# A change to a kernel

A Trainium2 kernel in Tile. Each change is traced through the code before it is run; then its result is given, and at the end why.

## The inputs

From the reference program:

~~~python
D_MODEL = 1024
BATCH = 1
SEQ = 1024
DEPTH = 1
GRID_W = 64
CTX_LEN = 256
D_SSM = D_MODEL // 2
SSM_GROUP_CH = 16
SSM_GROUPS = D_SSM // SSM_GROUP_CH
SSM_STATE = 64
D_POOL = D_MODEL // 2
POOL_WINDOWS = (2, 4, 8, 16)
POOL_GROUP_CH = D_POOL // len(POOL_WINDOWS)
FFN_HIDDEN = ((8 * D_MODEL // 3 + 255) // 256) * 256
RMS_EPS = 1e-6
DT_MIN = 1e-3
DT_MAX = 1e-1
kernel_name = "hybrid_s5_pool_prefix_dit_block"
_drawn_inputs = setup_inputs
def setup_inputs(seed: int = 0) -> dict:
    key = jax.random.key(seed)
    ks = jax.random.split(key, 28)
    f32 = jnp.float32
    def nrm(k, shape, scale):
        return jax.random.normal(k, shape, f32) * scale
    G, P, CH = SSM_GROUPS, SSM_STATE, SSM_GROUP_CH
    n_idx = jnp.arange(P, dtype=f32)
    return {
        "x": nrm(ks[0], (BATCH, SEQ, D_MODEL), 1.0),
        "c": nrm(ks[1], (BATCH, D_MODEL), 1.0),
        "ctx": nrm(ks[2], (BATCH, CTX_LEN, D_MODEL), 1.0),
        "c_ctx": nrm(ks[3], (D_MODEL,), 1.0),
        "w_mod": nrm(ks[4], (DEPTH, D_MODEL, 6 * D_MODEL), 0.5 * D_MODEL ** -0.5),
        "b_mod": nrm(ks[5], (DEPTH, 6 * D_MODEL), 0.01),
        "norm1_g": 1.0 + nrm(ks[6], (DEPTH, D_MODEL), 0.05),
        "norm2_g": 1.0 + nrm(ks[7], (DEPTH, D_MODEL), 0.05),
        "w_in": nrm(ks[8], (DEPTH, D_MODEL, D_SSM + D_POOL + 2 * D_MODEL), D_MODEL ** -0.5),
        "s5_a_re": -0.5 + nrm(ks[9], (DEPTH, 2, G, P), 0.01),
        "s5_a_im": math.pi * n_idx + nrm(ks[10], (DEPTH, 2, G, P), 0.01),
        "s5_log_dt": jax.random.uniform(ks[11], (DEPTH, 2, G), f32, math.log(DT_MIN), math.log(DT_MAX)),
        "s5_b_re": nrm(ks[12], (DEPTH, 2, G, P, CH), (2 * CH) ** -0.5),
        "s5_b_im": nrm(ks[13], (DEPTH, 2, G, P, CH), (2 * CH) ** -0.5),
        "s5_c_re": nrm(ks[14], (DEPTH, 2, G, CH, P), (2 * P) ** -0.5),
        "s5_c_im": nrm(ks[15], (DEPTH, 2, G, CH, P), (2 * P) ** -0.5),
        "s5_d": nrm(ks[16], (DEPTH, D_SSM), 0.5),
        "w_glu": nrm(ks[17], (DEPTH, D_SSM, D_SSM), D_SSM ** -0.5),
        "b_glu": nrm(ks[18], (DEPTH, D_SSM), 0.01),
        "pool_w": nrm(ks[19], (DEPTH, len(POOL_WINDOWS), POOL_GROUP_CH, POOL_GROUP_CH), POOL_GROUP_CH ** -0.5),
        "pool_scale": 1.0 + nrm(ks[20], (DEPTH, D_POOL), 0.1),
        "w_branch_a": nrm(ks[21], (DEPTH, D_SSM, D_MODEL), D_SSM ** -0.5),
        "w_branch_b": nrm(ks[22], (DEPTH, D_POOL, D_MODEL), D_POOL ** -0.5),
        "w_out": nrm(ks[23], (DEPTH, D_MODEL, D_MODEL), D_MODEL ** -0.5),
        "w_ffn_in": nrm(ks[24], (DEPTH, D_MODEL, 2 * FFN_HIDDEN), D_MODEL ** -0.5),
        "w_ffn_out": nrm(ks[25], (DEPTH, FFN_HIDDEN, D_MODEL), FFN_HIDDEN ** -0.5),
        "final_norm_g": 1.0 + nrm(ks[26], (D_MODEL,), 0.05),
    }
def setup_inputs(seed=0):
    import zlib
    import numpy as np
    out = dict(_drawn_inputs(seed))
    spreads = {}
    factors = {'ctx': 64.0,
     'c_ctx': 64.0,
     'b_mod': 5.765,
     'norm1_g': 6.41,
     'norm2_g': 3.575,
     's5_a_re': 64.0,
     's5_a_im': 64.0,
     's5_log_dt': 64.0,
     's5_b_re': 64.0,
     's5_b_im': 64.0,
     's5_c_re': 64.0,
     's5_c_im': 64.0,
     'w_glu': 8.0,
     'b_glu': 64.0,
     'pool_scale': 3.741}
    for name, (base, spread) in spreads.items():
        noise = np.random.default_rng([zlib.crc32(name.encode()), seed]).standard_normal(out[name].shape)
        drawn = base * np.exp(spread * noise) if base else spread * noise
        out[name] = __import__('jax').numpy.asarray(drawn.astype(out[name].dtype))
    for name, factor in factors.items():
        out[name] = (out[name] * factor).astype(out[name].dtype)
    return out
~~~

## The kernel

This version passes the check below. Parts that the changes do not touch are left out, as marked.

~~~python
import math
from collections import deque
from contextlib import ExitStack
import numpy as np
import concourse.bass as bass
import concourse.tile as tile
from concourse import mybir
from concourse.masks import make_identity
F32 = mybir.dt.float32
F32R = mybir.dt.float32r
I32 = mybir.dt.int32
AF = mybir.ActivationFunctionType
OP = mybir.AluOpType
# ... lines 14 to 19 left out
def half_pi_parts():
    parts, rest = [], math.pi / 2
    for _ in range(4):
        e = math.floor(math.log2(abs(rest)))
        q = 2.0 ** (e - 9)
        p = round(rest / q) * q
        parts.append(p)
        rest -= p
# ... lines 28 to 34 left out
class Weights:
# ... lines 36 to 55 left out
    def prep(self):
# ... lines 57 to 69 left out
        nc.scalar.activation(hi, src, AF.Copy)
# ... lines 71 to 82 left out
class Kernel:
# ... lines 84 to 90 left out
    def pool(self, name, side="left", bufs=1, space=None):
        kw = {"space": space} if space is not None else {"side": side, "reuse_waits": "tile"}
        return self.tc.tile_pool(name=name, bufs=bufs, **kw)
    def tmp(self):
        return self.const.tile([128, 512], F32, name="tmp", bufs=3)
    def raw(self):
        return self.wp.tile([128, 2048], F32, name="raw", bufs=2)
    def wt(self):
        return self.wp.tile([128, 1024], F32R, name="wt", bufs=5)
# ... lines 100 to 109 left out
    def rstd(self, pool, ss, n, tag, bufs=1):
        nc = self.nc
        new = lambda x: pool.tile([128, n], F32, name=tag + x, bufs=bufs)
        v, w, y, t = new("v"), new("w"), new("y"), new("t")
        nc.vector.tensor_scalar(v, ss, 1.0 / D, EPS, op0=OP.mult, op1=OP.add)
        nc.vector.tensor_scalar(w, ss, -0.5 / D, -0.5 * EPS, op0=OP.mult, op1=OP.add)
        nc.vector.tensor_scalar(y.bitcast(I32), v.bitcast(I32), -0.5, 1597463007.0,
                                op0=OP.mult, op1=OP.add)
        for _ in range(3):
            if n == 1:
                nc.vector.scalar_tensor_tensor(t, y, w, y, op0=OP.mult, op1=OP.mult)
            else:
                nc.vector.tensor_tensor(t, y, y, op=OP.mult)
                nc.vector.tensor_tensor(t, t, w, op=OP.mult)
            nc.vector.scalar_tensor_tensor(y, t, 1.5, y, op0=OP.add, op1=OP.mult)
        return y
# ... lines 126 to 130 left out
    def run(self):
# ... lines 132 to 134 left out
        self.ps = es.enter_context(self.pool("ps", bufs=8, space=bass.MemoryType.PSUM))
# ... lines 136 to 193 left out
        self.bp = es.enter_context(self.pool("bpool", side="right"))
# ... lines 195 to 224 left out
        at = 0
# ... lines 226 to 231 left out
    def constants(self):
        nc, const = self.nc, self.const
        self.ident = const.tile([128, 128], F32, name="ident")
        make_identity(nc, self.ident)
# ... lines 236 to 244 left out
    def warm_up(self):
        nc = self.nc
        p = self.psum()
        for i in range(12):
            nc.tensor.matmul(p[:, :128], self.ident, self.ident, start=True, stop=True)
        nc.scalar.activation(self.cols[:, 0:1], self.sgn, AF.Silu)
    def columns(self, i):
        nc, rows = self.nc, self.rows[i]
        n, at = rows.shape[0], (0, 16, 72)[i]
        p = self.psum()
        nc.tensor.transpose(p[:, :n], rows, self.ident[:n, :n])
# ... lines 256 to 261 left out
        if i == 2:
            nc.tensor.transpose(p[:16, 96:128], self.drow, self.ident[:32, :32])
# ... lines 264 to 278 left out
    def modulate(self, p, w, m, z, dst):
        nc = self.nc
        tmp = self.tmp()
        nc.scalar.activation(tmp[:, :w], p[:, :w], AF.Identity, scale=m[:, 2 + z:3 + z], bias=m[:, z:z + 1])
        nc.vector.tensor_copy(dst[0], tmp[:, :w])
        nc.gpsimd.tensor_tensor(dst[1], tmp[:, :w], dst[0].bitcast(F32), op=OP.subtract)
    def startup(self, hs):
# ... lines 286 to 295 left out
        def load_mod_part(kp, s, k0=0, n=8):
            if k0 == 0:
                wm[kp, s] = (ep.tile([128, 8, 256], F32, name=f"wm{kp}{s}") if kp < 2 else
                             sp.tile([128, 8, 256], F32, name="wm", bufs=2))
# ... lines 300 to 306 left out
        def load_slab(k):
            w = sp.tile([128, 384], F32, name="slab", bufs=3)
            nc.sync.dma_start(w, self.w_in[0, k * 128:k * 128 + 128, 512:896])
            slab_raw[k] = w
        def split_slab(k):
            t = self.wt()
            hi, lo = t[:, 0:384], t[:, 384:768]
            nc.scalar.activation(hi, slab_raw[k], AF.Copy)
# ... lines 315 to 320 left out
        def scales(t0, n):
            r = self.rstd(sp, ss[:, t0:t0 + n], n, f"r{t0}")
# ... lines 323 to 326 left out
        def mod_rows(kp):
            rows[kp] = sp.tile([2, 2, 256], F32, name="mrow", bufs=2)
            p = self.psum()
            for s in range(2):
                for k in range(8):
                    nc.tensor.matmul(p[:2, s * 256:s * 256 + 256], self.cols[:, k:k + 9:8], wm[kp, s][:, k],
                                     start=(k == 0 and s == 0), stop=(k == 7), skip_group_check=True)
            nc.vector.tensor_copy(rows[kp].rearrange("z s m -> z (s m)"), p[:2])
        def mod_cols(kts):
            p = self.psum()
            for kt in kts:
                for s in range(2):
                    c = (kt % 2) * 128
                    nc.tensor.transpose(p[:, (kt % 2) * 4 + 2 * s:(kt % 2) * 4 + 2 * s + 2],
                                        rows[kt // 2][:, s, c:c + 128], self.ident[:2, :2])
            for kt in kts:
                m, o = self.mods[:, kt], (kt % 2) * 4
                nc.vector.tensor_scalar(m[:, 0:2], p[:, o:o + 2], self.cols[:, 16 + kt:17 + kt], None, op0=OP.add)
                nc.vector.tensor_scalar(m[:, 2:4], p[:, o + 2:o + 4], self.cols[:, 24 + kt:25 + kt],
                                        self.cols[:, 64 + kt:65 + kt], op0=OP.add, op1=OP.mult)
        def trans(kt, hh):
            p = self.psum()
            for i in range(4):
                nc.tensor.transpose(p[:, i * 128:i * 128 + 128], x3[:, 4 * hh + i, kt * 128:kt * 128 + 128], self.ident)
            dst = [a[:, kt, hh * 512:hh * 512 + 512] for a in self.h]
            self.modulate(p, 512, self.mods[:, kt], 0, dst)
        def mm(kt, q):
            wh, wl = slabs[kt]
            a = tuple(x[:, kt, q * 512:q * 512 + 512] for x in self.h)
            for j in range(3):
                c = slice(j * 128, j * 128 + 128)
                self.mm3([self.ub[j][q]], wh[:, c], wl[:, c], [a], kt == 0, kt == 7)
# ... lines 359 to 404 left out
        trans(0, 0)
        trans(1, 0)
        squares(7)
        scales(4, 4)
        trans(2, 0)
# ... lines 410 to 417 left out
        trans(3, 0)
# ... lines 419 to 421 left out
        trans(0, 1)
        self.drain(6)
        mm(2, 0)
        trans(1, 1)
        self.drain(6)
        mm(3, 0)
        trans(2, 1)
# ... lines 429 to 431 left out
        trans(3, 1)
# ... lines 433 to 435 left out
        trans(4, 0)
# ... lines 437 to 440 left out
        trans(4, 1)
# ... lines 442 to 444 left out
        trans(5, 0)
# ... lines 446 to 451 left out
        trans(5, 1)
# ... lines 453 to 455 left out
        trans(6, 0)
        trans(6, 1)
# ... lines 458 to 462 left out
        trans(7, 0)
        trans(7, 1)
# ... lines 465 to 479 left out
    def scale_ctx(self, sp):
# ... lines 481 to 487 left out
        r = self.rstd(sp, ss[:, 0], 2, "rc")
        for t in range(2):
            nc.vector.tensor_scalar(self.xc[:, t], self.xc[:, t], r[:, t:t + 1], None, op0=OP.mult)
    def input_proj(self):
# ... lines 492 to 515 left out
        for kt in range(8):
            if kt == 2:
                self.mm_ub(7, 0)
            if kt == 5:
# ... lines 520 to 523 left out
            for t in range(2):
                nc.tensor.transpose(p[:, t * 128:t * 128 + 128], self.xc[:, t, kt * 128:kt * 128 + 128], self.ident)
            self.modulate(p, 256, self.mods[:, kt], 1, [b[:, kt] for b in hc])
            if kt >= 5:
# ... lines 528 to 539 left out
        for m in range(4):
            ps = self.proj(hc, side)
            ut = ut if m == 0 else new_ut()
            for q in range(2):
                nc.scalar.activation(ut[:, 4 - 4 * q:8 - 4 * q, 0:128][:, ::-1],
                                     ps[q].rearrange("p (t n) -> p t n", t=4), AF.Copy)
            nc.scalar.activation(ut[:, :, 128:160][:, ::-1], ps[2][:, :256].rearrange("p (t n) -> p t n", t=8), AF.Copy)
# ... lines 547 to 563 left out
    def pool_diff(self, ep, j):
# ... lines 565 to 568 left out
        up = ep.tile([128, 80, 16], F32, name="up", bufs=2)
# ... lines 570 to 576 left out
        while True:
            a, b = (1, 0) if width == 2 else (width // 4, width // 4)
            s = ep.tile([128, 80, 16], F32, name="s", bufs=3)
# ... lines 580 to 589 left out
        dn = ep.tile([128, 80, 16], F32, name="s", bufs=3)[:, 0:64].rearrange("p (t i) b -> p t i b", t=8)
# ... lines 591 to 603 left out
    def s5_trans_a(self):
        nc, par = self.nc, self.bpar
        p = self.psum()
        for i in range(3):
            nc.tensor.transpose(p[:, i * 64:i * 64 + 64], self.nat[:, i].rearrange("q s p -> q (s p)"),
                                self.ident[:64, :64])
# ... lines 610 to 626 left out
    def s5_trans_b(self, kind, hf):
# ... lines 628 to 630 left out
        for c in range(8):
            nc.tensor.transpose(p[:, c * 64:c * 64 + 64], self.nats[kind][hf * 8 + c], self.ident[:64, :64])
        v = p.rearrange("p (c q) -> p q c", c=8)
        if kind == "c":
            nc.scalar.activation(own, v, AF.Copy, scale=self.nsgn)
        else:
            nc.scalar.activation(own, v, AF.Copy)
        nc.scalar.activation(exc[0:64], v[64:128], AF.Copy)
        nc.scalar.activation(exc[64:128], v[0:64], AF.Copy)
# ... lines 640 to 650 left out
    def s5_discretize_a(self):
# ... lines 652 to 666 left out
        def ts(a, s1, op0, s2=None, op1=None, o=None):
            o = new() if o is None else o
            if op1 is None:
                V.tensor_scalar(o, a, s1, None, op0=op0)
            else:
                V.tensor_scalar(o, a, s1, s2, op0=op0, op1=op1)
# ... lines 673 to 697 left out
        are, aim, ldt = (self.aparam[:, i] for i in range(3))
# ... lines 699 to 786 left out
    def build_e(self, sp):
        nc = self.nc
        sh = [128, 4, 16, 8]
        before = None
        for i in range(17):
# ... lines 792 to 803 left out
            if before:
                e, dst = before
                p = self.psum()
                for g in range(4):
                    nc.tensor.transpose(p[:, g * 128:g * 128 + 128], e[:, g].rearrange("p c t -> p (c t)"), self.ident)
                et = sp.tile([128, 960], F32, name="out", bufs=2)[:, :512]
                nc.scalar.activation(et, p, AF.Copy)
# ... lines 811 to 814 left out
    def ef_tiles(self, sp):
        return sp.tile([128, 576], F32, name="ef", bufs=4), sp.tile([128, 576], F32, name="eft", bufs=2)
    def build_f(self, sp):
        nc = self.nc
        sh = [128, 4, 9, 16]
        before, ends = None, None
        kb = {}
        def end(u):
            dg = sp.tile([16, 16, 4], F32, name="dg")
            nc.vector.tensor_tensor(dg, self.ident[:16, :16, None].to_broadcast([16, 16, 4]),
# ... lines 825 to 829 left out
        for i in range(18):
            u, d = i // 2, 1 - i % 2
            if i < 16:
                if d == 1:
                    kb[u] = sp.tile([128, 960], F32, name="out", bufs=2)[:16].rearrange("c (n g) -> c n g", g=4)
# ... lines 835 to 847 left out
            if before:
# ... lines 849 to 853 left out
                for g in range(4):
                    nc.tensor.matmul(p[:16, g * 128:g * 128 + 128], self.own_exc["b"][:, 0][:, bd * 32 + bu * 4 + g],
                                     f[:, g, bd:bd + 8].rearrange("p s c -> p (s c)"),
                                     start=True, stop=True, skip_group_check=True)
                v = p[:16].rearrange("p (g n) -> p n g", g=4)
                if bd == 1:
                    nc.scalar.activation(kb[bu][:, 0:128], v, AF.Copy)
                else:
                    nc.scalar.activation(kb[bu][:, 128:240], v[:, 16:128], AF.Copy)
# ... lines 863 to 866 left out
    def chunk_states(self, es):
# ... lines 868 to 871 left out
        def load_u(m, q=nc.sync):
            U[m] = ep.tile([128, 8, 160], F32, name="U", bufs=3)
            q.dma_start(U[m], self.uT[m].rearrange("(g c) t n -> (c t) g n", g=8))
        def load_e(m, d, q=nc.sync):
            ET[m, d] = ep.tile([128, 8, 128], F32, name="ET", bufs=4)
# ... lines 877 to 887 left out
        for m in range(4):
            for d in range(2):
                for g0, n in ((0, 3), (3, 3), (6, 2)):
                    p = self.psum()
                    for i in range(n):
                        nc.tensor.matmul(p[:, i * 160:i * 160 + 160], ET[m, d][:, g0 + i], U[m][:, g0 + i],
                                         start=True, stop=True, skip_group_check=True)
                    pv = p[:, :n * 160].rearrange("p (g n) -> p g n", g=n)
                    v = V[d][:, 1 - d:9 - d, m * 8 + g0:m * 8 + g0 + n].rearrange("p i g b -> p g i b")
                    nc.scalar.activation(v[:, :, :, 0:16], pv[:, :, 0:128].rearrange("p g (i b) -> p g i b", b=16),
                                         AF.Copy)
                    nc.scalar.activation(v[:, :, :, 16:20], pv[:, :, 128:160].rearrange("p g (i b) -> p g i b", b=4),
                                         AF.Copy)
# ... lines 901 to 905 left out
    def scan_steps(self):
# ... lines 907 to 919 left out
        def swap(d, src, n):
            A.activation(sw[d][0:64, :, :n], src[64:128], AF.Copy)
            A.activation(sw[d][64:128, :, :n], src[0:64], AF.Copy)
# ... lines 923 to 935 left out
        X = work[:, 0:4].rearrange("p (z i) (s q) -> p z (i s) q", z=2, q=64)
        tot = [V[0][:, 8], V[1][:, 0]]
        for lo, first, n in ((16, 0, 4), (0, 4, 15)):
# ... lines 939 to 942 left out
            A.activation(X[0:64, 1, first:first + n], X[64:128, 0, first:first + n], AF.Copy)
            A.activation(X[64:128, 1, first:first + n], X[0:64, 0, first:first + n], AF.Copy)
# ... lines 945 to 955 left out
        for d in range(2):
            x, xs = (X[:, z, 3:19, d * 32:d * 32 + 32].rearrange("p b g -> p g b") for z in range(2))
            A.activation(T[d], x if d == 0 else x[:, :, ::-1], AF.Copy)
            Ts.append(xs if d == 0 else xs[:, :, ::-1])
# ... lines 960 to 972 left out
    def f_loads(self, fp, m):
        nc = self.nc
        Fw = fp.tile([128, 2, 8, 128], F32, name="Fw", bufs=2)
        nc.sync.dma_start(Fw, self.Fd[m])
        M = fp.tile([128, 2, 128, 4], F32, name="M", bufs=2)
        nc.sync.dma_start(M.rearrange("p u n g -> p (u n g)"), self.Md[m].rearrange("c t u w -> (c t) (u w)"))
        U = fp.tile([128, 8, 128], F32, name="U2", bufs=2)
        nc.sync.dma_start(U, self.uT[m].rearrange("(g c) t n -> (c t) g n", g=8)[:, :, 0:128])
        return Fw, M, U
    def f_phase(self, fp, m, loads):
# ... lines 983 to 985 left out
        for hf in range(2):
            p = self.psum()
            for i in range(4):
                g = hf * 4 + i
                o = p[:, i * 128:i * 128 + 128]
                nc.tensor.matmul(o, M[:, hf, :, i], U[:, g], start=True, stop=False, skip_group_check=True)
                for d in range(2):
                    nc.tensor.matmul(o, Fw[:, d, g], self.V[d][:, d:d + 8, m * 8 + g, 0:16],
                                     start=False, stop=(d == 1), skip_group_check=True)
# ... lines 995 to 999 left out
    def at1(self, dt=F32R):
        return self.ap1.tile([128, 512], dt, name="a1", bufs=36)
    def at2(self, dt=F32R):
        return self.ap2.tile([128, 512], dt, name="a2", bufs=32)
    def ld(self, src=None):
        t = self.bp.tile([128, 512], F32, name="ld", bufs=7)
# ... lines 1006 to 1008 left out
    def split_a(self, src, new, eng=None, sub=None):
        hi, lo = new(), new()
        if eng:
            eng.tensor_copy(hi, src)
        else:
            self.nc.scalar.activation(hi, src, AF.Copy)
        (sub or self.nc.gpsimd).tensor_tensor(lo, src, hi.bitcast(F32), op=OP.subtract)
        return hi, lo
    def mod_sections(self, todo, work=None, sums=None):
        nc = self.nc
        w, acc, at = {}, {}, [0]
# ... lines 1020 to 1026 left out
        def finish(h):
# ... lines 1028 to 1032 left out
            for j in range(4):
                nc.tensor.matmul(p[:, j:j + 1], a[:, j * 128:j * 128 + 128], self.ones[:, 0:1],
                                 start=(j == 0), stop=True, skip_group_check=True)
# ... lines 1036 to 1046 left out
        def steps():
            for i in range(ahead):
                load(i)
            for i in range(n):
# ... lines 1051 to 1053 left out
                if k == 0:
                    a = self.at1(F32) if work is None else sums[:, h]
# ... lines 1056 to 1068 left out
    def late_gates(self):
# ... lines 1070 to 1072 left out
        def tiles():
# ... lines 1074 to 1079 left out
            for i, (kind, j, q, _) in enumerate(srcs):
                if i + 3 < len(srcs):
                    got.append(self.ld(srcs[i + 3][3]))
                (ds if kind == "d" else ys).setdefault(j, []).append(
                    self.split_a(got[i], self.at1, nc.vector, nc.vector if i % 2 else None))
                yield
        def pool_mm(j):
# ... lines 1087 to 1089 left out
            for q in range(2):
                t = self.tmp()
                nc.vector.tensor_scalar(t, ps[q], self.cols[:, 80 + j:81 + j], None, op0=OP.mult)
                row.append(self.split_a(t, self.at1, nc.vector))
            self.yb.append(row)
        tiles = tiles()
# ... lines 1096 to 1111 left out
    def branch(self, acts, left, side=None):
        wh, wl = self.W8.take(min(2, left))
        ps = [self.psum() for _ in range(2)]
        for k in range(4):
            self.mm3(ps, wh[:, k], wl[:, k], acts[k], k == 0, k == 3)
            if side:
                next(side, None)
        return ps
    def branches(self):
        nc = self.nc
        ya = []
        for m in range(4):
            ps = self.branch(self.ys, 2, self.sections)
            if m == 3:
                self.flush_sections()
            ts = []
            for q in range(2):
                t, u = self.ld(), self.ld()
                nc.scalar.activation(t, ps[q], AF.Sigmoid, bias=self.cols[:, 84 + m:85 + m])
                hi, lo = self.ys[m][q]
                nc.vector.tensor_tensor(u, hi.bitcast(F32), lo.bitcast(F32), op=OP.add)
                nc.vector.tensor_tensor(t, t, u, op=OP.mult)
                ts.append(t)
            ya.append([self.split_a(t, self.at2, nc.vector) for t in ts])
        self.g1row = self.row(self.gd[0], "g1row")
        merged = []
        def load_gates(m):
            return [[self.ld(self.sigd[c][m][:, q * 512:q * 512 + 512]) for q in range(2)] for c in "ba"]
        g = load_gates(0)
        for m in range(8):
            pb = self.branch(self.yb, 15 - 2 * m)
            gb, ga = g
            for q in range(2):
                nc.vector.tensor_tensor(gb[q], pb[q], gb[q], op=OP.mult)
            pa = self.branch(ya, 14 - 2 * m)
            if m + 1 < 8:
                g = load_gates(m + 1)
            for q in range(2):
                nc.vector.tensor_tensor(ga[q], pa[q], ga[q], op=OP.mult)
            for q in range(2):
                nc.vector.tensor_tensor(ga[q], ga[q], gb[q], op=OP.add)
            merged.append([self.split_a(ga[q], self.at2 if m < 4 else self.at1) for q in range(2)])
            if m >= 5:
                self.out_weights(m - 5, 0)
        return merged
    def out_weights(self, k, q):
        w = self.ld(self.w_out[0, k * 128:k * 128 + 128, q * 512:q * 512 + 512])
        self.nc.vector.tensor_tensor(w, w, self.g1row[:, q * 512:q * 512 + 512], op=OP.mult)
        self.W[k, q] = self.split_a(w, self.at1 if q == 0 else self.at2)
    def out_proj(self, merged):
        nc, W = self.nc, self.W
        def mm(p, k, t, q):
            s = slice((t % 4) * 128, (t % 4) * 128 + 128)
            mh, ml = (a[:, s] for a in merged[k][t // 4])
            wh, wl = W[k, q]
            nc.tensor.matmul(p, mh, wh, start=(k == 0), stop=False)
            nc.tensor.matmul(p, mh, wl, start=False, stop=False)
            nc.tensor.matmul(p, ml, wh, start=False, stop=(k == 7))
        x1 = [[None, None] for _ in range(8)]
        xl = {}
        def load_x(t, q):
            src = bass.AP(tensor=self.x.tensor, offset=self.x.offset + t * D + q * 512,
                          ap=[[8 * D, 8], [64 * D, 16], [1, 512]])
            xl[t, q] = self.ld(src)
        def evac(p, t, q):
            x1[t][q] = self.at1(F32)
            nc.vector.tensor_tensor(x1[t][q], p, xl.pop((t, q)), op=OP.add)
        ps = [self.psum() for _ in range(8)]
        for k in range(8):
            if k + 3 < 8:
                self.out_weights(k + 3, 0)
            self.out_weights(k, 1)
            if k >= 6:
                load_x(2 * k - 12, 0)
                load_x(2 * k - 11, 0)
            for t in range(8):
                mm(ps[t], k, t, 0)
                if k == 7:
                    if t + 4 < 8:
                        load_x(t + 4, 0)
# ... lines 1192 to 1212 stand in the diff
        self.W8.prep()
        for t in range(8):
            p = self.psum()
            for k in range(8):
                mm(p, k, t, 1)
            if t + 2 < 8:
# ... lines 1219 to 1227 stand in the diff
        for q in range(2):
# ... lines 1229 to 1235 stand in the diff
        w_out = self.w_ffn_out[0]
        def load_wo(m):
            for q in range(2):
                wo[m, q] = self.ld(w_out[m * 128:m * 128 + 128, q * 512:q * 512 + 512])
        def split_wo(m):
            for q in range(2):
                w = wo[m, q]
                nc.vector.tensor_tensor(w, w, self.g2row[:, q * 512:q * 512 + 512], op=OP.mult)
                wo[m, q] = self.split_a(w, self.at1 if m % 2 == 0 else self.at2)
        def mms(ps, w, qs):
            for k in range(8):
                self.mm3([ps[q] for q in qs], w[0][:, k], w[1][:, k], [h2[k][q] for q in qs], k == 0, k == 7)
        def evac(m, pg, pu, qs):
            ts = [self.tmp() for _ in qs]
            for t, q in zip(ts, qs):
                nc.scalar.activation(t, pg[q], AF.Silu)
            for t, q in zip(ts, qs):
                nc.vector.tensor_tensor(t, t, pu[q], op=OP.mult)
            for t, q in zip(ts, qs):
                hid[m, q] = self.split_a(t, self.at2)
        def part_a(m, sides=()):
            todo = [m - 1, m] if m % 2 and m > 1 else [0, 1] if m == 2 else []
            for i in todo[:1]:
                load_wo(i)
            pg = [self.psum() for _ in range(2)]
            mms(pg, self.W8.take(), (0, 1))
            for side in sides[:1]:
                side()
            for i in todo[:1]:
                split_wo(i)
            for i in todo[1:]:
                load_wo(i)
            pu = [self.psum() for _ in range(2)]
            mms(pu, self.W8.take(), (0, 1))
            for side in sides[1:]:
                side()
            for i in todo[1:]:
                split_wo(i)
            evac(m, pg, pu, (0, 1))
        def part_a_halves(m, between):
            wg = self.W8.take()
            wu = self.W8.take(0)
            for q in range(2):
                pg, pu = {q: self.psum()}, {q: self.psum()}
                mms(pg, wg, (q,))
                if q == 1:
                    self.W8.prep()
                mms(pu, wu, (q,))
                evac(m, pg, pu, (q,))
                if q == 0:
                    between()
        def mm_b(p, m, t, q, first, last):
            ah, al = (a[:, (t % 4) * 128:(t % 4) * 128 + 128] for a in hid[m, t // 4])
            wh, wl = wo[m, q]
            nc.tensor.matmul(p, ah, wh, start=first, stop=False)
            nc.tensor.matmul(p, ah, wl, start=False, stop=False)
            nc.tensor.matmul(p, al, wh, start=False, stop=last)
        def part_b(ms, done=None):
            for t in range(8):
                for q in range(2):
                    p = self.psum()
                    for m in ms:
                        mm_b(p, m, t, q, m == ms[0], m == ms[-1])
                    nc.vector.tensor_tensor(x1[t][q], x1[t][q], p, op=OP.add)
                if done:
                    done(t)
        sections = self.mod_sections((5,))
        def between():
            trans1()
            for _ in range(8):
                next(sections, None)
        def rest():
            for _ in sections:
                pass
        def flush():
            self.flush_sections()
            self.g2row = self.row(self.gd[1], "g2row")
        part_a_halves(0, between)
        self.fin = self.row(self.final_norm_g, "g1row")
        for b in range(NB - 1):
            part_a(2 * b + 1, (rest, flush) if b == 0 else ())
# ... lines 1317 to 1324 left out
        part_b(range(2 * NB - 4, 2 * NB), lambda t: self.finish(x1[t], t))
    def finish(self, xt, t):
        nc = self.nc
        r = self.row_rstd(xt, "f")
# ... lines 1329 to 1357 left out
~~~

## The check

Each version is built for the chip and then run in the instruction-level simulator with its race detector on. The run must end, and the outputs must be finite and agree with the reference within bounds. A version can fail by a data race, a semaphore race, a deadlock, NaN or inf, wrong values, a read of memory that it has not written, or a refusal by the build. The simulator fills memory that was never written with NaN and refuses most reads of bytes that still belong to an earlier tile. Tile gives a tile its slot at its first write; tiles of one tag take their slots in the order in which the code first writes them, while other ready work may be reordered; a deadlock over slots is found when the kernel is built. The race detector takes semaphore waits and drains, with what follows from them, as order. Queue order serves between TensorE's matmuls and transposes, except in the row-tile case below; on another engine it does not order a compute instruction's write after an earlier compute instruction's read, whatever the distance. It also counts as data races, when nothing orders them, two engines on one PSUM bank and 32-partition quadrant, reads included; two matmuls from different row tiles of one tiling mode into one bank and quadrant; and two Pool instructions in which different Q7 cores both read or both write the same 16 partitions, the cores being counted from each operand's start partition. A wait on an engine's compute instruction covers its earlier compute instructions. Most reads of SBUF or PSUM bytes last written under another tensor's name are refused, padding included.

## Change 1, to the kernel above

~~~diff
--- before.py
+++ after.py
@@ -1192,21 +1192,22 @@
                     evac(ps[t], t, 0)
         h2 = [[None, None] for _ in range(8)]
         sh2, sc2 = self.section[3], self.section[4]
-        diag = {}
+        rs, xs = {}, {}
         def norm(t):
-            r = self.row_rstd(x1[t], "n")
-            diag[t] = self.bp.tile([128, 128], F32, name="diag", bufs=6)
-            nc.vector.tensor_scalar(diag[t], self.ident, r, None, op0=OP.mult)
-        def trans(hh):
-            for kt in range(8):
+            rs[t] = self.row_rstd(x1[t], "n")
+        def scale(hh, q):
+            for t in range(4 * hh, 4 * hh + 4):
+                xs[t] = self.at1(F32)
+                nc.scalar.activation(xs[t], x1[t][q], AF.Copy, scale=rs[t])
+        def trans(hh, q):
+            for kt in range(4 * q, 4 * q + 4):
                 p = self.psum()
                 for i in range(4):
-                    t = hh * 4 + i
-                    nc.tensor.matmul(p[:, i * 128:i * 128 + 128], x1[t][kt // 4][:, (kt % 4) * 128:(kt % 4) * 128 + 128],
-                                     diag[t], start=True, stop=True, skip_group_check=True)
+                    nc.tensor.transpose(p[:, i * 128:i * 128 + 128],
+                                        xs[hh * 4 + i][:, (kt % 4) * 128:(kt % 4) * 128 + 128], self.ident)
                 tm = self.tmp()
                 nc.vector.tensor_scalar(tm, p, sc2[:, kt:kt + 1], sh2[:, kt:kt + 1], op0=OP.mult, op1=OP.add)
-                h2[kt][hh] = self.split_a(tm, self.at2 if kt < 4 else self.at1)
+                h2[kt][hh] = self.split_a(tm, self.at2 if kt < 4 else self.at1, None, nc.vector if kt % 2 else None)
         load_x(0, 1)
         load_x(1, 1)
         self.W8.prep()
@@ -1219,9 +1220,18 @@
                 load_x(t + 2, 1)
             evac(p, t, 1)
             norm(t)
+            if t == 4:
+                scale(0, 0)
             if t == 5:
-                trans(0)
-        return x1, h2, lambda: trans(1)
+                trans(0, 0)
+                scale(0, 1)
+            if t == 6:
+                trans(0, 1)
+        def rest():
+            for q in range(2):
+                scale(1, q)
+                trans(1, q)
+        return x1, h2, rest
     def row_rstd(self, xt, tag):
         nc, bp = self.nc, self.bp
         ss = bp.tile([128, 2], F32, name=tag + "ss", bufs=2)
@@ -1229,7 +1239,7 @@
             nc.scalar.activation(self.tmp(), xt[q], AF.Square, accum_out=ss[:, q:q + 1])
         s1 = bp.tile([128, 1], F32, name=tag + "s1", bufs=2)
         nc.vector.tensor_tensor(s1, ss[:, 0:1], ss[:, 1:2], op=OP.add)
-        return self.rstd(bp, s1, 1, tag, 2)
+        return self.rstd(bp, s1, 1, tag, 6)
     def ffn(self, x1, h2, trans1):
         nc = self.nc
         hid, wo = {}, {}
~~~

### Trace

1. The hunks in order.
 - Hunk 1a: `diag` (tag "diag", 6 × [128,128] F32 in `bp`) goes. `rs[t]` keeps the [128,1] result of `row_rstd`.
 - Hunk 1b: `scale(hh, q)` writes four `xs[t]`, [128,512] F32, tag "a1" (36 slots), on ScalarE.
 - Hunk 1c: `trans(hh, q)` covers kt = 4q..4q+3, with `nc.tensor.transpose` in place of the matmul with `diag`. Odd kt subtract on VectorE.
 - Hunk 2: the calls move to t = 4, 5, 6, and the returned callable is `rest`.
 - Hunk 3: `rstd` tiles "nv", "nw", "ny", "nt" (and the "f" set) go from 2 to 6 slots.

2. Values. The old product is out[m,n] = sum over k of x1[k,m]·diag[k,n] = x1[n,m]·r[n]. The new one scales row n by r[n], then transposes, which gives the same number. Columns are `(kt % 4) * 128` of `xs`, taken from `x1[t][q]` with q = kt // 4. For kt = 0, q = 0, columns 0..127; for kt = 5, q = 1, columns 128..255; for kt = 7, columns 384..511. All match the removed `x1[t][kt // 4]`.

3. Which `xs` does each `trans` see? At t=4 `scale(0, 0)` sets xs[0..3] from half 0. At t=5 `trans(0, 0)` reads those, and only then does `scale(0, 1)` rebind the names. At t=6 `trans(0, 1)` reads half 1. In `rest` the order is scale(1,0), trans(1,0), scale(1,1), trans(1,1). Each rebinding makes a new tile, so the earlier transposes keep theirs. `scale(0, 1)` needs x1[0..3][1], evacuated at t = 0..3, and `rest` needs x1[4..7] and rs[4..7], all made by t=7.

4. Is h2 complete when read? `part_a_halves` with q=0 reads `h2[k][q]` for k = 0..7, q=0: kt 0..3 are made at t=5 and kt 4..7 at t=6, before the return. Then `between()` calls `trans1()`, which is now `rest`, and fills h2[0..7][1] before the q=1 products. The `rest` inside `ffn` is a separate local name.

5. Operands. `activation(xs[t], x1[t][q], AF.Copy, scale=rs[t])` has SBUF F32 tensors and a [128,1] scale; the Trainium skill's ScalarE page allows a per-partition pointer scale, and `s5_trans_b` uses `AF.Copy, scale=self.nsgn`. The transpose is a [128,128] F32 input with F32 `self.ident` into a [128,128] F32 slice of a 2 KiB bank. Four fill the bank, 4·512 B = 2048 B. The PSUM page's odd-count and stepped-output warnings concern 1- and 2-byte elements; these are 4-byte. Nothing accumulates, so a repeated clear of has_written bits does not alter data already there.

6. Are the "ny" slots enough? rs[0..3] are last read by `scale(0, 1)` at t=5, after `norm(5)`. Live at that point: rs[0..5], six tiles, six slots. `norm(6)` then finds four freed; the live ones are 4, 5, 6 and later 7, until `rest`. The other three tags die inside `rstd`. With 2 slots this would block; the third hunk gives 6, which is exact. "nss" and "ns1" stay at 2 and are read only inside `row_rstd`.

7. Tag "a1" in phase one. `merged[4..7]` hold 4·2·2 = 16 slots and W[k,0] up to 16. At k=7 the pairs W[0..6,0] have had their last matmul, so 16 + 2 + 8 for x1[t][0] is 26. Unchanged.

8. Tag "a1" in phase two. Does anything exceed 36?
 - Start: merged 16 + x1[.][0] 8 = 24. By t=3: 28; then merged[4..7][0] (8) has had its last reader, because index t // 4 becomes 1.
 - t=4: 8 + 8 + 5 = 21; after `scale(0, 0)` 25.
 - t=5: x1[5][1] makes 26; `trans(0, 0)` puts h2 in a2; even without the release of the old xs, `scale(0, 1)` reaches 30, and 26 after it.
 - t=6: 27 with x1[6][1]; `trans(0, 1)` adds 8 for h2[4..7][0], giving 35. Its xs then go: 31.
 - t=7: 32; merged[.][1] goes: 24.
 - `rest`: scale(1,0) makes 28; back to 24 after trans(1,0). scale(1,1) makes 28, and h2[4..7][1] brings exactly 36 at kt=7.
 Every release counted depends only on instructions earlier in the code, so no cycle arises.

9. Is another a1 tile alive at that 36? `ys` and `yb` end in `branches`. The section accumulator `a = self.at1(F32)` sits in the loop of `steps()`, and the `next(sections, None)` calls come after `trans1()`, so it appears when 32 are live. `split_wo` also comes later, in `part_a(2)` or after. The earlier accumulators are flushed at m == 3 of `branches`; parts of `flush_sections` are left out, but the passing lines do not show a later reader.

10. Tag "a2", 32 slots. At t=5: W[k,1] 16 + merged[0..3][1] 8 + h2[0..3][0] 8 = 32, the halves merged[0..3][0] having ended at t=3. In `rest`: W and merged are done; h2 8 + hid[0,0] 2 + 8 = 18. Fits.

11. Tags "tmp" and PSUM. `tm` is read by its split alone; each Square result has no reader. Each `p` of `trans` is read once by `tensor_scalar`. Neither is held across a later request, so 3 and 8 slots suffice.

12. Ordering. `xs` has a ScalarE writer and a TensorE reader; `lo` on odd kt has a VectorE writer after ScalarE wrote `hi`. All are pool tiles, for which Tile derives semaphores. The removed `diag` took with it only waits on its own tile. `x1` is later overwritten in `part_b` by VectorE; the ScalarE read of it in `scale` is a tracked access, so that write waits. All partitions start at 0, so no VectorE inputs differ in quadrant.

13. Space. `diag` frees 6·512 = 3072 B per partition. Eight small tags gain 4 slots each of a 4-byte column, 32 tiles; at 32 B padding that is 1024 B. The total falls.

14. Weighing. No fault was found on the printed lines. The riskiest point is the "a1" count of exactly 36 in `trans(1, 1)`, closed by `bufs=36` and by the section accumulator's first write following `trans1()`; next is the six live "ny" tiles, closed by `self.rstd(bp, s1, 1, tag, 6)`. A deadlock would be the likeliest failure if an unseen line holds one more a1 tile. The forecast is a pass.

Verdict before the run: it passes the check (chance of passing: 88 in 100).

### Result

The version passed the check.

## Why change 1 passed

A near version deadlocked:

~~~text
DeadlockException: Deadlock detected!
Tile ld_5738 (needed by I-5739, InstDMACopy from kernel.py::1026) is waiting for a slot of tag 'ld' (without tag= or offset=, a tile's tag is its name) of pool 'bpool' (bufs=7); all of that tag's slots are held by ld_5155, ld_5204, ld_5253, ld_5302, ld_5359, ld_5734, ld_5736.
Tile ny_5217 (needed by I-5221, InstTensorScalarPtr from kernel.py::116) is waiting for a slot of tag 'ny' (without tag= or offset=, a tile's tag is its name) of pool 'bpool' (bufs=2); all of that tag's slots are held by ny_5119, ny_5168.
If the tiles on a line above must be live at the same time, raise bufs= for their tag or give some of them another tag.
[cut]
~~~

From that version to this one:

~~~diff
--- before.py
+++ after.py
@@ -1240,5 +1240,5 @@
         s1 = bp.tile([128, 1], F32, name=tag + "s1", bufs=2)
         nc.vector.tensor_tensor(s1, ss[:, 0:1], ss[:, 1:2], op=OP.add)
-        return self.rstd(bp, s1, 1, tag, 2)
+        return self.rstd(bp, s1, 1, tag, 6)
     def ffn(self, x1, h2, trans1):
         nc = self.nc
~~~

The likeliest break is the lifetime of `rs[t]`, the "ny" tile that `rstd` returns. The old `diag[t]` was built from `r` at once, so two slots sufficed. Now `scale(hh, q)` reads `rs[t]` once per half. For t = 0..3 the second read is in `scale(0, 1)`, called at t == 5 after `norm(5)`, so in code order rs[0..5], six tiles, are live. `return self.rstd(bp, s1, 1, tag, 6)` supplies six slots.

The near version differs only in that argument, 2. Its message shows `ny_5217` waiting with `bufs=2`, held by `ny_5119` and `ny_5168`; likely rs[2] behind rs[0] and rs[1]. Those two cannot be released before their half-1 reads. The half-1 `xs` tiles share tag "a1" with half 0's xs[2], which is first written earlier and needs rs[2]. Tile's rule, from the check's text, is that tiles of one tag are first written in code order, so the wait closes on itself. The line about `ld_5738` is likely a consequence.

The other tight tags also fit: "a1" is forced to at most 34 of 36 in `rest`, and "a2" reaches 32 of 32 at t = 5. Fewer than six "ny" slots, other than two, was not run.

On a chip. No chip run of this version is shown, and a pass in the simulator leaves that open.

The trace in hindsight. Step 6 decided it: six live `rs` tiles against six slots, with the remark that 2 slots would block, which the near version's message confirms.

Step 8 is false in "h2[4..7][1] brings exactly 36 at kt=7", repeated in step 14. The last transposes, which free the four `xs`, precede the split of kt=7, so the forced peak is 28 + 6 = 34. Its "giving 35" at t=6 is likewise 27 + 6 = 33 forced.

Step 9 rested partly on left-out lines of `flush_sections` and `mod_sections`; the pass settles that no unseen "a1" tile blocked the build.

To carry over. When a change keeps a helper's returned tile for later reads instead of consuming it at once, count how many such tiles are live at the last read in code order and compare with `bufs` of that tile's tag inside the helper.
